# A change to a kernel

A Trainium2 kernel in raw Bass. Each change is traced through the code before it is run; then its result is given, and at the end why.

## The inputs

From the reference program:

~~~python
D_MODEL = 2048
BATCH = 1
SEQ = 256
DEPTH = 2
CHUNK = 64
EXPAND = 2
D_INNER = EXPAND * D_MODEL
HEAD_DIM = 128
N_HEADS = D_INNER // HEAD_DIM
N_LEFT_CHUNKS = 8
BAND = (N_LEFT_CHUNKS + 1) * CHUNK
REL_CLIP = 256
N_REL = 2 * REL_CLIP + 1
Q_BLOCK = 128
N_A_LAYERS = DEPTH // 2
N_B_LAYERS = DEPTH - N_A_LAYERS
EPS = 1e-6
NEG_INF = -1e30
N_META = 16
D_MIX = D_MODEL
CONV_W = D_MIX // 4
CONV_K = 31
HEAD_DIM_2 = 64
N_HEADS_2 = (D_MIX // 2) // HEAD_DIM_2
N_KV = 4
GROUP = N_HEADS_2 // N_KV
ATT_W = N_HEADS_2 * HEAD_DIM_2
KV_W = N_KV * HEAD_DIM_2
WINDOW = 128
BLOCK = 128
ROT_DIM = HEAD_DIM_2 // 4
ROPE_THETA = 500000.0
LRU_W = D_MIX // 4
LRU_HEADS = 8
LRU_HEAD_DIM = LRU_W // LRU_HEADS
LRU_CONV_K = 4
LRU_C = 8.0
IN_WIDTHS = (CONV_W, CONV_W, CONV_W,
             ATT_W, KV_W, KV_W, ATT_W,
             LRU_W, LRU_W)
IN_TOTAL = sum(IN_WIDTHS)
OUT_IN = CONV_W + ATT_W + LRU_W
LN_EPS = 1e-5
DEEPNORM_ALPHA = (2.0 * DEPTH) ** 0.25
NEG_INF_2 = -1e30
def setup_inputs(seed=0):
    out = dict(first_inputs(seed))
    for name, value in second_inputs(seed + 1).items():
        if name != "x":
            out[name + "_2"] = value
    return out
def setup_inputs(seed=0):
    import zlib
    import numpy as np
    out = dict(_drawn_inputs(seed))
    spreads = {}
    factors = {'a_norm': 8.0,
     'a_rel_bias': 8.0,
     'kv_norm': 8.0,
     'f_w': 2.912,
     'b_norm': 8.0,
     'final_norm': 2.888,
     'ln_in_g_2': 2.863,
     'conv_dw_b_2': 8.0,
     'conv_ln_g_2': 52.633,
     'conv_ln_b_2': 52.553,
     'conv_pw_b_2': 38.531,
     'attn_sinks_2': 48.367,
     'lru_conv_b_2': 8.0,
     'lru_ba_2': 200.0,
     'lru_bx_2': 64.0,
     'ln_in_b_2': 4.008}
    for name, (base, spread) in spreads.items():
        noise = np.random.default_rng([zlib.crc32(name.encode()), seed]).standard_normal(out[name].shape)
        drawn = base * np.exp(spread * noise) if base else spread * noise
        out[name] = __import__('jax').numpy.asarray(drawn.astype(out[name].dtype))
    for name, factor in factors.items():
        out[name] = (out[name] * factor).astype(out[name].dtype)
    return out
~~~

## The kernel

This version passes the check below. Parts that the changes do not touch are left out, as marked.

~~~python
from contextlib import ExitStack
import concourse.bass as bass
from concourse import mybir
import numpy as np
F32 = mybir.dt.float32
F32R = mybir.dt.float32r
ALU = mybir.AluOpType
ACT = mybir.ActivationFunctionType
AX_X = mybir.AxisListType.X
P = 128
D = 2048
KT = D // P
S = 256
META = 16
T = S + META
# ... lines 16 to 18 left out
UNIT_N = 256
PIECES = 4
PK = KT // PIECES
QKVG = 4
OUT_N = D // UNIT_N
# ... lines 24 to 29 left out
UNITS_ATT = QKVG * PAIRS
# ... lines 31 to 57 left out
def shape_constants():
# ... lines 59 to 69 left out
    meta = np.zeros((P, META), np.float32)
# ... lines 71 to 115 left out
        self.engine, self.sem, self.base, self.done = engine, sem, 0, 0
# ... lines 117 to 122 left out
VECTORS = ["a_norm", "b_norm", "kv_norm", "final_norm", "ln_in_g_2", "ln_in_b_2"]
def part_of(w, s, shape):
    return w[:, s, 0:1, :] if shape == "tile" else w[:, s, :, 0:P]
def build_program(nc, io, const_at):
    with ExitStack() as ctx:
        def sb(name, shape, dt=F32):
            return ctx.enter_context(nc.sbuf_tensor(name, shape, dt))
        def sem(name):
            return ctx.enter_context(nc.semaphore(name))
        w_raw = sb("w_raw", [P, PIECES, PK, UNIT_N])
        w_hi = sb("w_hi", [P, PIECES, PK, UNIT_N], F32R)
        w_lo = sb("w_lo", [P, PIECES, PK, UNIT_N], F32R)
        operand = sb("operand", [P, 4 * KT * T], F32R)
        x_res = sb("x_res", [P, KT, T])
        scratch = sb("scratch", [P, 17730])
        consts = sb("consts", [P, 2 * P])
        gains = sb("gains", [P, len(VECTORS) * KT])
        eps = sb("eps", [P, 2])
        proj = ctx.enter_context(nc.psum_tensor("proj", [P, 4, 512], F32))
        ps_s = ctx.enter_context(nc.psum_tensor("ps_s", [P, 2, 512], F32))
        ps_t = ctx.enter_context(nc.psum_tensor("ps_t", [P, 2, 512], F32))
        cum_dram = nc.dram_tensor("cumulative_log_forget", (HEADS, S), F32).ap()
        ident, ones = consts[:, 0:P], consts[:, P:2 * P]
        x1 = x_res[:, :, META:T]
# ... lines 147 to 152 left out
        q_t, k_t, v_t, g_t = qkvg
# ... lines 154 to 156 left out
        scores = one.take(2, 384)
        p_t = one.take(2, 384)
        v_tok = one.take(2, S)
# ... lines 160 to 162 left out
        rstd, rstd_column = norm_rstd[:, 0:S], norm_rstd[:, S:S + 2]
# ... lines 164 to 170 left out
        before = p_t.rearrange("p a b -> p (a b)")
# ... lines 172 to 222 left out
        ln_mu, ln_mean, ln_root, ln_rstd, ln_spare = (stats[:, n, :] for n in range(5))
        ln_sums = stats[:, 6:8, :]
        ln_sq = [stats[:, 8:12, :], stats[:, 12:16, :]]
        meta_in = scratch[0:META, 0:D]
# ... lines 227 to 231 left out
        pieces_split = sem("pieces_split")
        pieces_used = sem("pieces_used")
        half_copied = sem("half_copied")
        proj_free = sem("proj_free")
# ... lines 236 to 243 left out
        x_updated = sem("x_updated")
# ... lines 245 to 248 left out
        rstd_ready = sem("rstd_ready")
        scaled = sem("scaled")
# ... lines 251 to 269 left out
        exp_done = sem("exp_done")
        recip_ready = sem("recip_ready")
# ... lines 272 to 278 stand in the diff
        og_done = sem("og_done")
        og_hi = sem("og_hi")
        og_split = sem("og_split")
        dve_step = sem("dve_step")
        out_stored = sem("out_stored")
        meta_landed = sem("meta_landed")
# ... lines 285 to 290 stand in the diff
        rows_turned = sem("rows_turned")
        rows_copied = sem("rows_copied")
        ln_summable = sem("ln_summable")
        ln_summed = sem("ln_summed")
        ln_mu_ready = sem("ln_mu_ready")
        centred = sem("centred")
# ... lines 297 to 357 left out
        def gain(vector, k):
            column = VECTORS.index(vector) * KT + k
            return gains[:, column:column + 1]
# ... lines 361 to 363 left out
        def _(sp):
            def load_unit(unit, w, row0, column):
                for s in range(PIECES):
                    sp.wait_ge(pieces_split, unit * PIECES + s + 1)
                    rows = w[row0 + s * PK * P:row0 + (s + 1) * PK * P, :]
                    src = rows.rearrange("(k p) n -> p k n", p=P)[:, :, bass.ds(column, UNIT_N)]
                    sp.dma_start(w_raw[:, s], src).then_inc(raw_landed[s], 16)
# ... lines 371 to 375 left out
            def load_pair(phase, i, last):
                unit = UNIT0[phase] + QKVG * i
                n = pair0[phase] + i
                sp.wait_ge(bias_ready, n + 1)
# ... lines 380 to 384 left out
                sp.dma_start(bias_raw, src).then_inc(bias_landed, 16)
# ... lines 386 to 390 left out
            for phase in phases:
                if phase == "A":
                    load_unit(1, w_of[phase][1], 0, 0)
                else:
                    for c in (0, 1):
                        load_unit(UNIT0[phase] + c, w_of[phase][c], 0, 0)
                    sp.wait_ge(cum_copied, 1)
                    sp.dma_start(cum_dram, cum_row).then_inc(cum_stored, 16)
                    sp.wait_ge(cum_stored, 16)
# ... lines 400 to 402 left out
                with sp.Fori(0, OUT_N) as j:
                    for half in range(2):
                        load_unit(UNIT0[phase] + UNITS_ATT + 2 * j + half, w_out_of[phase], half * D, j * UNIT_N)
# ... lines 406 to 412 stand in the diff
                sp.dma_start(dst, io["shape_constants"][:, at:at + n]).then_inc(consts_2_in, 16)
            w_in = io["w_in_2"].rearrange("l d n -> (l d) n")
            w_out = io["w_out_2"].rearrange("l d n -> (l d) n")
            def load_rows(unit, w, row0, column, first=0):
                for s in range(PIECES):
                    sp.wait_ge(pieces_split, unit * PIECES + s + 1)
                    rows = w[bass.ds(row0 + (s + first) % PIECES * PK * P, PK * P), :]
                    src = rows.rearrange("(k p) n -> p k n", p=P)[:, :, bass.ds(column, UNIT_N)]
                    sp.dma_start(w_raw[:, s], src).then_inc(raw_landed[s], 16)
            with sp.Fori(0, DEPTH) as l:
                u0 = UNIT_2 + UNITS_2 * l
                sp.wait_ge(affine_act, 4 * l + 4)
                sp.wait_ge(affine_pool, 4 * l + 4)
# ... lines 426 to 441 left out
                for s in range(PIECES):
                    sp.wait_ge(pieces_split, (u0 + U_LRU) * PIECES + s + 1)
                    src = io["lru_blocks"][bass.ds(l, 1)].rearrange("a p t n -> p (a t) n")
                    sp.dma_start(w_raw[:, s, 0:1], src[:, s:s + 1, :]).then_inc(raw_landed[s], 16)
                load_columns(U_RGATE, COL["r_gate"], 2)
                for s in range(PIECES):
                    sp.wait_ge(pieces_split, (u0 + U_PW) * PIECES + s + 1)
                    src = io["conv_pw_w_2"][bass.ds(l, 1)].rearrange("a (k p) n -> p (a k) n", p=P)
                    sp.dma_start(w_raw[:, s, :, 0:P], src[:, :, s * P:(s + 1) * P]).then_inc(raw_landed[s], 16)
# ... lines 451 to 453 left out
            for c in range(4):
                for t in range(2):
                    sp.wait_ge(copied_out_dve if t == 0 else copied_out_act, c + 1)
                    sp.dma_start(io["out"][0, t * P:(t + 1) * P, c * 512:(c + 1) * 512],
                                 out_rows[:, t, c * 512:(c + 1) * 512]).then_inc(out_stored, 16)
            sp.wait_ge(out_stored, 16 * 8)
        @block.gpsimd
        def _(pool):
            pool.wait_ge(consts_in, 16 * 7)
            for phase in phases:
                if phase == "B":
                    pool.wait_ge(cum_copied, 1)
                with pool.Fori(0, PAIRS) as i:
# ... lines 467 to 470 left out
                    if phase == "B":
                        m = pool.tensor_copy(cum_pair, cum[:, :, bass.ds(2 * i, 2)]).then_inc(cum_picked, 1)
# ... lines 473 to 477 left out
                    else:
                        for t, cols, keys in ((0, slice(0, P), P), (1, slice(P, 384), S)):
                            m = pool.tensor_tensor(bias[:, :, cols], bias_raw[:, :, 0:keys],
                                                   cum_pair[:, t, :].unsqueeze(2).to_broadcast([P, 2, keys]), ALU.add)
                        m.then_inc(decay_ready, 1)
                        pool.wait_ge(decay_ready, i + 1)
# ... lines 484 to 497 stand in the diff
                    rows = slice(4 * c + 2, 4 * c + 4)
                    over_rows = [a[:, rows].unsqueeze(2).to_broadcast([P, 2, T]) for a in (g, b)]
                    pool.tensor_tensor(x_res[:, rows, :], x_res[:, rows, :], over_rows[0], ALU.mult).then_inc(affine_scaled, 1)
                    pool.wait_ge(affine_scaled, 4 * n + c + 1)
# ... lines 502 to 508 stand in the diff
                def divide_by_sums(i):
                    pool.wait_ge(recip_2_ready, PAIRS_2 * l + i + 1)
                    for rows, dst, part_sums, width in ((P, s2[:, :, 0:144], sums_2[:, 0, :], 144),
                                                        (P, s2[:, :, 146:418], sums_2[:, 1, :], T),
                                                        (META, sm[0:META, :, 0:META], sums_2[0:META, 2, :], META)):
# ... lines 514 to 517 left out
                pool.wait_ge(proj_free, OUTPUT_2 + OUTPUTS_2 * l + U_RX + 1 + 3)
# ... lines 519 to 532 left out
                pool.wait_ge(proj_free, OUTPUT_2 + OUTPUTS_2 * l + O_LRU + 3 + 3)
# ... lines 534 to 537 left out
        def _(act):
            act.sem_inc(s_added, 1)
            act.sem_inc(o_2_taken, 1)
            def split_hi(unit, s):
                piece = unit * PIECES + s
                act.wait_ge(raw_landed[s], 16 * unit + 16)
                act.wait_ge(pieces_used, piece + 1)
                act.activation(w_hi[:, s], w_raw[:, s], ACT.Copy).then_inc(hi_ready, 1)
            def copy_half(last_unit, output, bank):
# ... lines 547 to 552 stand in the diff
            def h_his(vector, dst, pairs):
                for pair_of_tiles in pairs:
                    for k in (2 * pair_of_tiles, 2 * pair_of_tiles + 1):
                        m = act.activation(dst[:, k, 0:S], x1[:, k, :], ACT.Identity, scale=gain(vector, k))
# ... lines 557 to 560 left out
            act.dma_start(vec_rows[0:len(VECTORS) * KT, :], io["norm_rows"]).then_inc(early_in, 16)
# ... lines 562 to 568 left out
            for j in range(KT // 2):
# ... lines 570 to 575 left out
                act.activation(squares, x1[:, 2 * j:2 * j + 2, :], ACT.Square).then_inc(squared, 1)
# ... lines 577 to 579 left out
            act.activation(fw_hi[:], fw, ACT.Copy).then_inc(fw_hi_ready, 1)
            def gated_hi(og0, c):
                act.wait_ge(og_done, og0 + 2 * c + 3)
                act.activation(gated[:, 4 * c:4 * c + 4, 0:S], og[:, 4 * c:4 * c + 4, :], ACT.Copy).then_inc(og_hi, 1)
            def pair(phase, i, last):
                n = pair0[phase] + i
                unit = UNIT0[phase] + QKVG * i
                output = OUTPUT0[phase] + QKVG * i
                for s in range(PIECES):
                    split_hi(unit + 2, s)
# ... lines 590 to 596 stand in the diff
                for h in range(2):
                    for t, (a, b) in enumerate(((0, P), (P, 384))):
                        act.activation(scores[:, h, a:b], scores[:, h, a:b], ACT.Exp, bias=row_max[:, t, h:h + 1],
# ... lines 600 to 603 left out
                    gated_hi(pair0[phase], 0)
                    gated_hi(pair0[phase], 1)
# ... lines 606 to 612 stand in the diff
                        split_hi(unit + 5, s)
                    copy_half(unit + 4, output + 4, 0)
            for phase in phases:
                r = phases.index(phase)
                if phase == "B":
                    h_his("b_norm", h_q, range(0, 4))
                root_of(r)
                if phase == "B":
                    h_his("b_norm", h_q, range(4, 8))
                    act.wait_ge(gate_exp_in, 1)
                    act.activation(gate_t, gate_u, ACT.Exp, scale=-1.0).then_inc(gate_exp, 1)
# ... lines 624 to 629 stand in the diff
                unit = UNIT0[phase] + UNITS_ATT
                og0 = pair0[phase]
# ... lines 632 to 635 left out
                def out_update(phase, j, bank, last=False):
                    unit = UNIT0[phase] + UNITS_ATT + 2 * j
                    output = OUTPUT0[phase] + UNITS_ATT + j
                    copy_half(unit + 1, output, bank)
                    act.wait_ge(x_updated, 8 * phases.index(phase) + j + 1)
                    if last and phase == "A":
                        h_his("kv_norm", h_kv, (7,))
                    act.activation(squares, x1[:, bass.ds(2 * j, 2), :], ACT.Square).then_inc(squared, 1)
# ... lines 644 to 656 left out
                if phase == "A":
                    act.wait_ge(pieces_used, PIECES * (u + 2))
                for s in range(PIECES):
                    if phase == "A":
                        h_his("kv_norm", h_kv, (2 * s, 2 * s + 1) if s < 3 else (6,))
# ... lines 662 to 670 stand in the diff
                        act.wait_ge(ln_sq_used, 4 * n + c - 1)
                    act.activation(ln_sq[c % 2], x_res[:, 4 * c:4 * c + 4, :], ACT.Square).then_inc(ln_squared, 1)
                act.wait_ge(ln_mean_ready, n + 1)
                act.activation(ln_root, ln_mean, ACT.Sqrt).then_inc(ln_root_ready, 1)
                def affine(c):
                    act.wait_ge(ln_scaled, 4 * n + c + 1)
                    for k in (4 * c, 4 * c + 1):
                        m = act.activation(x_res[:, k, :], x_res[:, k, :], ACT.Identity, scale=g[:, k:k + 1], bias=b[:, k:k + 1])
                    m.then_inc(affine_act, 1)
                affine(0)
                for c in range(4):
                    if c < 3:
                        affine(c + 1)
                    act.wait_ge(affine_act, 4 * n + c + 1)
# ... lines 685 to 691 stand in the diff
                act.activation(dst, proj[:, 2 * bank:2 * bank + 2, 0:T], ACT.Copy, scale=scale).then_inc(proj_free, 1)
            def hi_of(dst, src):
                act.activation(dst, src, ACT.Copy).then_inc(y_hi_ready, 1)
            with act.Fori(0, DEPTH) as l:
                u0 = UNIT_2 + UNITS_2 * l
                o0 = OUTPUT_2 + OUTPUTS_2 * l
                for j in range(4):
                    for s in range(PIECES):
                        split_hi(u0 + j + 1, s)
                    if j == 0:
                        act.wait_ge(exp_lam_in, l + 1)
                        act.activation(small[:, 1, :], small[:, 0, :], ACT.Exp, scale=-1.0).then_inc(exp_lam, 1)
                    copy_output(u0 + j, o0 + j, j % 2, slots[:, 2 * j:2 * j + 2, :], 0.5)
                act.wait_ge(proj_free, o0 + 4 + 2)
# ... lines 706 to 722 left out
                def split_part_hi(unit, s, shape):
                    act.wait_ge(raw_landed[s], 16 * unit + 16)
                    act.wait_ge(pieces_used, unit * PIECES + s + 1)
                    act.activation(part_of(w_hi, s, shape), part_of(w_raw, s, shape), ACT.Copy).then_inc(hi_ready, 1)
                def copy_turned(i):
                    act.wait_ge(turned_2, PAIRS_2 * l + i + 1)
                    act.activation(pt2, ps_t[:, :, 0:384], ACT.Copy).then_inc(pt2_ready, 1)
                def copy_head_outputs(i):
                    act.wait_ge(o_2_done, PAIRS_2 * l + i + 1)
                    act.activation(att[:, i, :], ps_t[:, 0, 0:T], ACT.Copy).then_inc(o_2_taken, 1)
                for i in range(PAIRS_2):
                    j = U_RX + i
                    u, o = u0 + j, o0 + j
                    if i == 7:
                        act.wait_ge(c_summed, l + 1)
                        act.wait_ge(rc_tap, 8 * l + 8)
                        act.activation(c_stat[:, 0, :], ps_s[:, 0, 0:T], ACT.Copy, scale=1.0 / CONV_D).then_inc(c_mu_ready, 1)
# ... lines 740 to 767 left out
                for t in range(CT):
                    split_hi(u0 + U_RGATE, t)
                    act.wait_ge(proj_free, o0 + O_LRU + t + 2)
                    bank = t % 2
# ... lines 772 to 805 left out
                for s in range(PIECES):
                    split_hi(u + 1, s)
                    act.wait_ge(proj_free, o + s + 2)
                    act.activation(conv[:, s, :], proj[:, 2 * (s % 2), 0:T], ACT.Identity,
                                   bias=vec[:, VEC["conv_pw_b"] + s:VEC["conv_pw_b"] + s + 1]).then_inc(proj_free, 1)
# ... lines 811 to 832 left out
        def _(pe):
            pe.sem_inc(pieces_used, PIECES)
            def multiply(unit, bank, rhs, first=True, last=True, chunk_wait=None):
                for s in range(PIECES):
                    pe.wait_ge(pieces_split, unit * PIECES + s + 1 + PIECES)
                    if chunk_wait is not None:
                        chunk_wait(s)
                    for kk in range(PK):
                        k = s * PK + kk
                        for t in range(2):
                            cols = slice(t * P, (t + 1) * P)
                            end = k == KT - 1
                            pe.matmul(proj[:, 2 * bank + t, :], w_hi[:, s, kk, cols], rhs[:, k, :],
                                      start=first and k == 0, stop=False)
# ... lines 847 to 852 stand in the diff
                pe.matmul(ps_t[:, 0, 0:S], ones, sumsq[:, 1, :], start=False, stop=True)
                for t in range(2):
                    for a in range(2):
                        m = pe.matmul(ps_t[:, 1, t:t + 1], sumsq[:, a, t * P:(t + 1) * P], ones[:, 0:1], start=a == 0, stop=a == 1)
                m.then_inc(norm_summed, 1)
            pe.wait_ge(early_in, 16 * 2)
            pe.transpose(ps_s[:, 0, 0:len(VECTORS) * KT], vec_rows[0:len(VECTORS) * KT, :],
                         ident[0:len(VECTORS) * KT, 0:len(VECTORS) * KT]).then_inc(vec_turned, 1)
# ... lines 861 to 871 left out
            def pair(phase, i, last):
                n = pair0[phase] + i
                unit = UNIT0[phase] + QKVG * i
                output = OUTPUT0[phase] + QKVG * i
                other = h_q if phase == "A" else h_kv
# ... lines 877 to 897 stand in the diff
                    multiply(unit + 4, 0, h_q)
# ... lines 899 to 905 stand in the diff
                m.then_inc(o_done, 1)
            def gates():
                pe.wait_ge(fw_split, 1)
                for k in range(KT):
                    if k % 2 == 0:
                        pe.wait_ge(h_split, KT // 2 + k // 2 + 1)
                    for t in range(2):
                        hi = h_kv[:, k, t * P:(t + 1) * P]
                        lo = h_kv[:, k, S + t * P:S + (t + 1) * P]
                        out = ps_s[:, t, 0:HEADS]
                        pe.matmul(out, hi, fw_hi[:, k, :], start=k == 0, stop=False)
# ... lines 917 to 922 stand in the diff
                pe.matmul(ps_s[:, 0, HEADS:2 * HEADS], ones, gate[:, 0, :], start=True, stop=False)
                pe.matmul(ps_s[:, 0, HEADS:2 * HEADS], tri, gate[:, 1, :], start=False, stop=True)
                pe.matmul(ps_s[0:HEADS, 1, 0:P], gate[:, 0, :], tri, start=True, stop=True)
                pe.matmul(ps_s[0:HEADS, 1, P:S], gate[:, 0, :], ones, start=True, stop=False)
                pe.matmul(ps_s[0:HEADS, 1, P:S], gate[:, 1, :], tri, start=False, stop=True).then_inc(cum_done, 1)
            for phase in phases:
# ... lines 929 to 934 left out
                pe.wait_ge(proj_free, OUTPUT0[phase] + 1)
# ... lines 936 to 940 left out
                multiply(UNIT0[phase], 0, h_q, chunk_wait=first_wait)
                if phase == "B":
                    running_sums()
# ... lines 944 to 950 stand in the diff
                        if s == 1:
# ... lines 952 to 979 stand in the diff
                pe.matmul(out, w_hi[:, s, kk, cols], lo, start=False, stop=False)
                return pe.matmul(out, w_lo[:, s, kk, cols], hi, start=False, stop=last)
            def multiply_piece(unit, bank, s, hi, lo, chunk_wait=None):
                pe.wait_ge(pieces_split, unit * PIECES + s + 1 + PIECES)
                if chunk_wait is not None:
# ... lines 985 to 989 left out
                m.then_inc(pieces_used, 1)
            def multiply_2(unit, output, bank, hi, lo, chunk_wait=None, after=()):
                pe.wait_ge(proj_free, output + 1)
                for s in range(PIECES):
                    multiply_piece(unit, bank, s, hi, lo, chunk_wait)
# ... lines 995 to 997 left out
            with pe.Fori(0, DEPTH) as l:
# ... lines 999 to 1011 left out
                def spread_keys(r):
                    pe.wait_ge(proj_free, o0 + U_K + 3)
# ... lines 1014 to 1020 left out
                def turn_values():
                    pe.wait_ge(k_spread_ready, KV_HEADS * l + 4)
                    pe.wait_ge(proj_free, o0 + U_V + 3)
# ... lines 1024 to 1028 left out
                def exchange_queries(r, banks):
                    pe.wait_ge(proj_free, o0 + U_Q + r + 3)
# ... lines 1031 to 1124 left out
            for c in range(4):
                pe.wait_ge(affine_act, 4 * DEPTH + c + 1)
                pe.wait_ge(affine_pool, 4 * DEPTH + c + 1)
                for t in range(2):
                    bank = (2 * c + t) % 4
# ... lines 1130 to 1136 left out
        def _(dve):
# ... lines 1138 to 1148 left out
            def take_scaled(output, bank, dst, scale=1.0):
                take_output(output, bank, dst)
                dve.wait_ge(proj_free, output + 3)
                dve.scalar_tensor_tensor(dst, dst, scale, rstd.unsqueeze(1).to_broadcast([P, 2, S]), ALU.mult, ALU.mult)\
                   .then_inc(scaled, 1)
# ... lines 1154 to 1161 left out
            def reciprocal_of_root(n):
                dve.wait_ge(root_ready, n + 1)
                step(dve.reciprocal(norm_rstd, norm_root))
                refine(norm_rstd, norm_mean, norm_spare).then_inc(rstd_ready, 1)
                dve.wait_ge(rstd_ready, n + 1)
            def h_los(first, vector, dst, pairs):
                for pair_of_tiles in pairs:
                    dve.wait_ge(h_hi, first + pair_of_tiles + 1)
# ... lines 1170 to 1179 left out
            dve.tensor_copy(gains[:], ps_s[:, 0, 0:len(VECTORS) * KT]).then_inc(vec_copied, 1)
# ... lines 1181 to 1198 left out
            def gated_lo(r, c):
                dve.wait_ge(og_hi, 8 * r + c + 1)
                chunk = slice(4 * c, 4 * c + 4)
# ... lines 1202 to 1204 left out
            dve.tensor_tensor(fw_lo[:], fw, fw_hi[:].bitcast(F32), ALU.subtract).then_inc(fw_split, 1)
            def pair(phase, i, last):
                n = pair0[phase] + i
                unit = UNIT0[phase] + QKVG * i
                output = OUTPUT0[phase] + QKVG * i
                for s in range(PIECES):
                    split_lo(unit + 2, s)
# ... lines 1212 to 1218 stand in the diff
                split_lo(unit + 4, 0)
                dve.wait_ge(s_added, n + 2)
                dve.tensor_reduce(row_max[:, 0, :], scores[:, :, 0:P], AX_X, ALU.max)
                dve.tensor_reduce(row_max[:, 1, :], scores[:, :, P:384], AX_X, ALU.max).then_inc(maxed, 1)
# ... lines 1223 to 1228 left out
                for h in range(2):
                    for t, (a, b) in enumerate(((0, P), (P, 384))):
                        m = dve.tensor_scalar(scores[:, h, a:b], scores[:, h, a:b], row_sum[:, t, h:h + 1], None, ALU.mult)
                m.then_inc(p_ready, 1)
                split_lo(unit + 4, 2)
                split_lo(unit + 4, 3)
                if last:
# ... lines 1236 to 1243 stand in the diff
                dve.scalar_tensor_tensor(tanh_g, tanh_g, 1.0, g_t, ALU.add, ALU.mult).then_inc(silu_ready, 1)
                if not last:
# ... lines 1246 to 1249 left out
            def gate_heads(n, head):
                dve.wait_ge(o_done, n + 1)
                dve.wait_ge(silu_ready, n + 1)
                dve.tensor_tensor(og[:, bass.ds(head, 2), :], ps_s[:, :, 0:S], tanh_g, ALU.mult).then_inc(og_done, 1)
# ... lines 1254 to 1271 left out
            def copy_sums():
                dve.wait_ge(cum_done, 1)
                dve.tensor_copy(cum, ps_s[:, 0, 0:2 * HEADS].rearrange("p (t h) -> p t h", t=2))
                dve.tensor_scalar(cum_row, ps_s[0:HEADS, 1, 0:S], -1.0, None, ALU.mult).then_inc(cum_copied, 1)
            for phase in phases:
# ... lines 1277 to 1303 left out
                def out_update(j, bank, last=False):
                    output = OUTPUT0[phase] + UNITS_ATT + j
                    take_output(output, bank, v_t)
# ... lines 1307 to 1316 stand in the diff
                        j = 2 * m + 1 + jj
                        u = unit + 2 * j
# ... lines 1319 to 1325 left out
                    split_lo(u + 1, s)
                for s in range(PIECES):
# ... lines 1328 to 1356 stand in the diff
                step(dve.reciprocal(ln_rstd, ln_root))
                step(refine(ln_rstd, ln_mean, ln_spare))
                def scale(c):
                    chunk = x_res[:, 4 * c:4 * c + 4, :]
                    dve.tensor_tensor(chunk, chunk, over(ln_rstd, 4), ALU.mult).then_inc(ln_scaled, 1)
                scale(0)
                scale(1)
                for c in range(4):
                    if c < 2:
                        scale(c + 2)
                    rows = slice(4 * c, 4 * c + 4)
# ... lines 1368 to 1374 stand in the diff
                dve.wait_ge(hi_ready, unit * PIECES + s + 1)
                dve.tensor_tensor(part_of(w_lo, s, shape), part_of(w_raw, s, shape), part_of(w_hi, s, shape).bitcast(F32),
                                  ALU.subtract).then_inc(pieces_split, 1)
            def lo_of(count, chunk, src):
# ... lines 1379 to 1386 left out
            with dve.Fori(0, DEPTH) as l:
# ... lines 1388 to 1565 left out
                def mixed(j, bank):
                    unit = u0 + U_OUT + j
                    output = o0 + O_OUT + j
# ... lines 1569 to 1616 left out
~~~

## The check

Each version is built for the chip and then run in the instruction-level simulator with its race detector on. The run must end, and the outputs must be finite and agree with the reference within bounds. A version can fail by a data race, a semaphore race, a deadlock, NaN or inf, wrong values, a read of memory that it has not written, or a refusal by the build. The simulator fills memory that was never written with NaN and refuses most reads of bytes that still belong to an earlier tile.

## Change 1, to the kernel above

~~~diff
--- before.py
+++ after.py
@@ -272,7 +272,6 @@
         p_ready = sem("p_ready")
         turned = sem("turned")
         pt_ready = sem("pt_ready")
-        v_tok_ready = sem("v_tok_ready")
         tanh_done = sem("tanh_done")
         silu_ready = sem("silu_ready")
         o_done = sem("o_done")
@@ -285,6 +284,9 @@
         meta_turned = sem("meta_turned")
         meta_copied = sem("meta_copied")
         final_scaled = sem("final_scaled")
+        gain_summed = sem("gain_summed")
+        ln_mu_raw = sem("ln_mu_raw")
+        final_chunk = sem("final_chunk")
         x_normed = sem("x_normed")
         consts_2_in = sem("consts_2_in")
         rows_landed = sem("rows_landed")
@@ -406,7 +408,8 @@
             sp.wait_ge(og_split, 16)
             sp.dma_start(meta_in, io["meta_tokens_2"]).then_inc(meta_landed, 16)
             load_unit(UNIT_2, io["w_in_2"][0], 0, COL["val"])
-            sp.wait_ge(x_normed, 2)
+            sp.wait_ge(x_normed, 1)
+            sp.wait_ge(final_scaled, 6)
             for dst, name in ((mask_2, "mask_2"), (cos, "cos"), (sin, "sin"), (perm, "perm"),
                               (spread.rearrange("p a b -> p (a b)"), "spread")):
                 at, n = const_at[name]
@@ -484,14 +487,13 @@
                         m = pool.tensor_tensor(bias, bias, mask.unsqueeze(1).to_broadcast([P, 2, 384]), ALU.add)
                     m.then_inc(bias_ready, 1)
             pool.wait_ge(rstd_ready, 3)
-            mine = range(2, KT, 3)
-            for k in mine:
-                m = pool.tensor_tensor(x1[:, k, :], x1[:, k, :], rstd, ALU.mult)
-            m.then_inc(final_scaled, 1)
-            pool.wait_ge(final_scaled, 1)
-            for k in mine:
-                m = pool.tensor_scalar(x1[:, k, :], x1[:, k, :], gain("final_norm", k), None, ALU.mult)
-            m.then_inc(x_normed, 1)
+            for c in (1, 2, 3):
+                k = 4 * c + 3
+                pool.tensor_tensor(x1[:, k, :], x1[:, k, :], rstd, ALU.mult).then_inc(final_scaled, 1)
+                pool.wait_ge(final_scaled, 2 * c - 1)
+                pool.tensor_tensor(x1[:, k, :], x1[:, k, :], gain("final_norm", k).to_broadcast([P, S]), ALU.mult)\
+                    .then_inc(final_scaled, 1)
+            pool.wait_ge(final_scaled, 6)
             def affine_half(n, g, b):
                 for c in range(4):
                     pool.wait_ge(ln_scaled, 4 * n + c + 1)
@@ -502,7 +504,7 @@
                     pool.tensor_tensor(x_res[:, rows, :], x_res[:, rows, :], over_rows[1], ALU.add).then_inc(affine_pool, 1)
             g, b = (gains[:, VECTORS.index(v) * KT:(VECTORS.index(v) + 1) * KT] for v in ("ln_in_g_2", "ln_in_b_2"))
             affine_half(0, g, b)
-            pool.wait_ge(x_normed, 2)
+            pool.wait_ge(x_normed, 1)
             pool.memset(r_pad[:, :, 0:3], 0.0)
             pool.memset(c_pad[:, :, 0:TAPS - 1], 0.0).then_inc(pads_ready, 1)
             with pool.Fori(0, DEPTH) as l:
@@ -547,6 +549,12 @@
                 act.wait_ge(pieces_used, PIECES * (last_unit + 2))
                 act.wait_ge(proj_free, output + 2)
                 act.activation(part, proj[:, 2 * bank:2 * bank + 2, S:512], ACT.Copy).then_inc(half_copied, 1)
+            def take_values(last_unit, output, bank):
+                act.wait_ge(pieces_used, PIECES * (last_unit + 2))
+                for t in range(2):
+                    act.activation(v_tok[:, :, t * P:(t + 1) * P],
+                                   proj[:, 2 * bank + t, 0:S].rearrange("p (h d) -> p h d", h=2), ACT.Copy,
+                                   scale=rstd_column[:, t:t + 1]).then_inc((half_copied, proj_free)[t], 1)
             def root_of(n):
                 act.wait_ge(mean_ready, n + 1)
                 act.activation(norm_root, norm_mean, ACT.Sqrt).then_inc(root_ready, 1)
@@ -590,7 +598,8 @@
                 copy_half(unit + 1, output + 1, 1)
                 for s in range(PIECES):
                     split_hi(unit + 3, s)
-                copy_half(unit + 2, output + 2, 0)
+                act.wait_ge(scaled, 3 * n + 2)
+                take_values(unit + 2, output + 2, 0)
                 split_hi(unit + 4, 0)
                 split_hi(unit + 4, 1)
                 act.wait_ge(negmax_ready, n + 1)
@@ -606,7 +615,7 @@
                 copy_half(unit + 3, output + 3, 1)
                 act.wait_ge(turned, n + 1)
                 act.activation(p_t, ps_t[:, :, 0:384], ACT.Copy).then_inc(pt_ready, 1)
-                act.wait_ge(scaled, QKVG * n + 4)
+                act.wait_ge(scaled, 3 * n + 3)
                 act.activation(tanh_g, g_t, ACT.Tanh).then_inc(tanh_done, 1)
                 if not last:
                     for s in range(PIECES):
@@ -624,6 +633,7 @@
                 for s in range(PIECES):
                     split_hi(UNIT0[phase] + 1, s)
                 copy_half(UNIT0[phase], OUTPUT0[phase], 0)
+                act.wait_ge(rstd_ready, r + 1)
                 with act.Fori(0, PAIRS - 1) as i:
                     pair(phase, i, False)
                 pair(phase, PAIRS - 1, True)
@@ -662,9 +672,12 @@
                     split_hi(u + 2, s)
                 out_update(phase, j, 1, last=True)
             root_of(2)
-            def layer_norm(n, g, b):
+            def layer_norm(n, g, b, first=False):
                 act.wait_ge(ln_summed, n + 1)
-                act.activation(ln_mu, ps_t[:, 0, 0:T], ACT.Copy, scale=1.0 / D).then_inc(ln_mu_ready, 1)
+                if first:
+                    act.activation(ln_mu, ps_s[:, 1, 0:T], ACT.Copy, scale=1.0 / D).then_inc(ln_mu_raw, 1)
+                else:
+                    act.activation(ln_mu, ps_t[:, 0, 0:T], ACT.Copy, scale=1.0 / D).then_inc(ln_mu_ready, 1)
                 for c in range(4):
                     act.wait_ge(centred, 4 * n + c + 1)
                     if c >= 2:
@@ -685,7 +698,7 @@
                     act.wait_ge(affine_pool, 4 * n + c + 1)
                     act.activation(in_hi[:, 4 * c:4 * c + 4, :], x_res[:, 4 * c:4 * c + 4, :], ACT.Copy).then_inc(in_hi_ready, 1)
             g, b = (gains[:, VECTORS.index(v) * KT:(VECTORS.index(v) + 1) * KT] for v in ("ln_in_g_2", "ln_in_b_2"))
-            layer_norm(0, g, b)
+            layer_norm(0, g, b, first=True)
             def copy_output(unit, output, bank, dst, scale=1.0):
                 act.wait_ge(pieces_used, PIECES * (unit + 2))
                 act.wait_ge(proj_free, output + 2)
@@ -847,6 +860,19 @@
                             m = pe.matmul(proj[:, 2 * bank + t, 0:S], w_lo[:, s, kk, cols], rhs[:, k, 0:S],
                                           start=False, stop=last and end)
                     m.then_inc(pieces_used, 1)
+            def multiply_values(unit, bank, operand_kv):
+                for s in range(PIECES):
+                    pe.wait_ge(pieces_split, unit * PIECES + s + 1 + PIECES)
+                    for kk in range(PK):
+                        k = s * PK + kk
+                        for t in range(2):
+                            out = proj[:, 2 * bank + t, 0:UNIT_N]
+                            hi = operand_kv[:, k, t * P:(t + 1) * P]
+                            lo = operand_kv[:, k, S + t * P:S + (t + 1) * P]
+                            pe.matmul(out, hi, w_hi[:, s, kk, :], start=k == 0, stop=False)
+                            pe.matmul(out, hi, w_lo[:, s, kk, :], start=False, stop=False)
+                            m = pe.matmul(out, lo, w_hi[:, s, kk, :], start=False, stop=k == KT - 1)
+                    m.then_inc(pieces_used, 1)
             def norm_sum(n, ready):
                 pe.wait_ge(sumsq_ready, ready)
                 pe.matmul(ps_t[:, 0, 0:S], ones, sumsq[:, 0, :], start=True, stop=False)
@@ -877,21 +903,18 @@
                 pe.wait_ge(proj_free, output + 2)
                 multiply(unit + 1, 1, other)
                 pe.wait_ge(proj_free, output + 3)
-                multiply(unit + 2, 0, other)
-                pe.wait_ge(scaled, QKVG * n + 2)
+                multiply_values(unit + 2, 0, other)
+                pe.wait_ge(scaled, 3 * n + 2)
                 pe.wait_ge(og_done, n + 1)
                 for h in range(2):
                     pe.matmul(ps_s[:, h, 0:P], q_t[:, h, 0:P], k_t[:, h, 0:P], start=True, stop=True)
                     m = pe.matmul(ps_s[:, h, P:384], q_t[:, h, P:S], k_t[:, h, :], start=True, stop=True)
                 m.then_inc(scores_done, 1)
                 multiply(unit + 3, 1, h_q)
-                pe.wait_ge(scaled, QKVG * n + 3)
                 pe.wait_ge(p_ready, n + 1)
                 for h in range(2):
                     for c in range(3):
-                        pe.transpose(ps_t[:, h, c * P:(c + 1) * P], scores[:, h, (0, P, 2 * P)[c]:(0, P, 2 * P)[c] + P], ident)
-                    for t in range(2):
-                        m = pe.transpose(ps_s[:, h, t * P:(t + 1) * P], v_t[:, h, t * P:(t + 1) * P], ident)
+                        m = pe.transpose(ps_t[:, h, c * P:(c + 1) * P], scores[:, h, (0, P, 2 * P)[c]:(0, P, 2 * P)[c] + P], ident)
                 m.then_inc(turned, 1)
                 if not last:
                     pe.wait_ge(proj_free, output + 5)
@@ -899,7 +922,6 @@
                     values(n)
             def values(n):
                 pe.wait_ge(pt_ready, n + 1)
-                pe.wait_ge(v_tok_ready, n + 1)
                 for h in range(2):
                     pe.matmul(ps_s[:, h, 0:S], v_tok[:, h, 0:P], p_t[:, h, 0:S], start=True, stop=False)
                     m = pe.matmul(ps_s[:, h, P:S], v_tok[:, h, P:S], p_t[:, h, S:384], start=False, stop=True)
@@ -917,6 +939,11 @@
                         pe.matmul(out, hi, fw_lo[:, k, :], start=False, stop=False)
                         m = pe.matmul(out, lo, fw_hi[:, k, :], start=False, stop=k == KT - 1)
                 m.then_inc(z_done, 1)
+            def turn_meta():
+                pe.wait_ge(meta_landed, 16)
+                for k in range(KT):
+                    m = pe.transpose(ps_s[:, 0, k * META:(k + 1) * META], meta_in[:, k * P:(k + 1) * P], ident[0:META, 0:META])
+                m.then_inc(meta_turned, 1)
             def running_sums():
                 pe.wait_ge(logf_ready, 1)
                 pe.matmul(ps_s[:, 0, 0:HEADS], tri, gate[:, 0, :], start=True, stop=True)
@@ -944,7 +971,7 @@
                 with pe.Fori(0, PAIRS - 1) as i:
                     pair(phase, i, False)
                 pair(phase, PAIRS - 1, True)
-                def halves(j, bank, peeled=False):
+                def halves(j, bank, peeled=False, meta=False):
                     unit = UNIT0[phase] + UNITS_ATT + 2 * j
                     pe.wait_ge(proj_free, OUTPUT0[phase] + UNITS_ATT + j + 1)
                     def first_wait(s):
@@ -952,28 +979,31 @@
                             values(pair0[phase] + PAIRS - 1)
                         pe.wait_ge(og_split, 8 * r + s + 1)
                     multiply(unit, bank, gated[:, 0:KT], last=False, chunk_wait=first_wait if peeled else None)
+                    if meta:
+                        turn_meta()
                     wait = (lambda s: pe.wait_ge(og_split, 8 * r + 4 + s + 1)) if peeled else None
                     multiply(unit + 1, bank, gated[:, KT:2 * KT], first=False, chunk_wait=wait)
                 halves(0, 0, peeled=True)
                 with pe.Fori(0, (OUT_N - 2) // 2) as m:
                     for jj in range(2):
                         halves(2 * m + 1 + jj, (1 + jj) % 2)
-                halves(OUT_N - 1, 1)
+                halves(OUT_N - 1, 1, meta=phase == "B")
             norm_sum(2, 24)
-            pe.wait_ge(meta_landed, 16)
-            for k in range(KT):
-                m = pe.transpose(ps_s[:, 0, k * META:(k + 1) * META], meta_in[:, k * P:(k + 1) * P], ident[0:META, 0:META])
-            m.then_inc(meta_turned, 1)
+            pe.wait_ge(ln_summable, 1)
+            pe.wait_ge(gain_summed, OUT_N + 1)
+            pe.matmul(ps_s[:, 1, 0:T], ones, ln_sums[:, 0, :], start=True, stop=False)
+            pe.matmul(ps_s[:, 1, 0:T], ones, ln_sums[:, 1, :], start=False, stop=True).then_inc(ln_summed, 1)
             def layer_norm_sums(n, summable):
-                pe.wait_ge(ln_summable, summable)
-                pe.matmul(ps_t[:, 0, 0:T], ones, ln_sums[:, 0, :], start=True, stop=False)
-                pe.matmul(ps_t[:, 0, 0:T], ones, ln_sums[:, 1, :], start=False, stop=True).then_inc(ln_summed, 1)
+                if summable is not None:
+                    pe.wait_ge(ln_summable, summable)
+                    pe.matmul(ps_t[:, 0, 0:T], ones, ln_sums[:, 0, :], start=True, stop=False)
+                    pe.matmul(ps_t[:, 0, 0:T], ones, ln_sums[:, 1, :], start=False, stop=True).then_inc(ln_summed, 1)
                 for c in range(4):
                     pe.wait_ge(ln_squared, 4 * n + c + 1)
                     for k in range(4):
                         m = pe.matmul(ps_t[:, 1, 0:T], ones, ln_sq[c % 2][:, k, :], start=c + k == 0, stop=c + k == 6)
                     m.then_inc(ln_sq_used, 1)
-            layer_norm_sums(0, 1)
+            layer_norm_sums(0, None)
             def products(bank, t, s, kk, cols, hi, lo, first, last):
                 out = proj[:, 2 * bank + t, 0:T]
                 pe.matmul(out, w_hi[:, s, kk, cols], hi, start=first, stop=False)
@@ -1212,7 +1242,6 @@
                 take_scaled(output + 1, 1, k_t)
                 for s in range(PIECES):
                     split_lo(unit + 3, s)
-                take_scaled(output + 2, 0, v_t)
                 dve.wait_ge(scores_done, n + 1)
                 dve.wait_ge(bias_ready, n + 2)
                 dve.tensor_tensor(scores, ps_s[:, :, 0:384], bias, ALU.add).then_inc(s_added, 1)
@@ -1236,8 +1265,6 @@
                     gated_lo(phases.index(phase), 0)
                     gated_lo(phases.index(phase), 1)
                 take_scaled(output + 3, 1, g_t, scale=0.5)
-                dve.wait_ge(turned, n + 1)
-                dve.tensor_copy(v_tok, ps_s[:, :, 0:S]).then_inc(v_tok_ready, 1)
                 if not last:
                     split_lo(unit + 5, 0)
                 dve.wait_ge(tanh_done, n + 1)
@@ -1307,10 +1334,21 @@
                     dve.wait_ge(proj_free, output + 3)
                     xs = x1[:, bass.ds(2 * j, 2), :]
                     dve.tensor_tensor(xs, xs, v_t, ALU.add).then_inc(x_updated, 1)
+                    if phase == "B":
+                        dve.wait_ge(x_updated, 8 * r + j + 1)
+                        dve.wait_ge(gain_summed, j + 1)
+                        for t in range(2):
+                            column = VECTORS.index("final_norm") * KT + 2 * j + t
+                            m = dve.scalar_tensor_tensor(ln_sums[:, t:t + 1, META:T], x1[:, bass.ds(2 * j + t, 1), :],
+                                                         gains[:, bass.ds(column, 1)], ln_sums[:, t:t + 1, META:T],
+                                                         ALU.mult, ALU.add)
+                        m.then_inc(gain_summed, 1)
                     if not last:
                         dve.wait_ge(squared, 8 * (r + 1) + j + 1)
                         dve.tensor_tensor(sumsq, sumsq, squares, ALU.add).then_inc(sumsq_ready, 1)
                 step(dve.memset(sumsq, 0.0))
+                if phase == "B":
+                    dve.memset(ln_sums, 0.0).then_inc(gain_summed, 1)
                 out_update(0, 0)
                 with dve.Fori(0, (OUT_N - 2) // 2) as m:
                     for jj in range(2):
@@ -1328,29 +1366,48 @@
                     if phase == "A":
                         h_los(KT // 2, "kv_norm", h_kv, (2 * s, 2 * s + 1) if s < 3 else (6,))
                     split_lo(u + 2, s)
+                if phase == "B":
+                    dve.wait_ge(meta_turned, 1)
+                    dve.tensor_copy(x_res[:, :, 0:META], ps_s[:, 0, 0:KT * META].rearrange("p (k m) -> p k m", m=META))\
+                       .then_inc(meta_copied, 1)
+                    dve.wait_ge(meta_copied, 1)
+                    dve.tensor_reduce(ln_sums[:, 0, 0:META], x_res[:, :, 0:META].rearrange("p k t -> p t k"), AX_X, ALU.add)\
+                       .then_inc(ln_summable, 1)
                 out_update(j, 1, last=True)
             dve.wait_ge(squared, 24)
             dve.tensor_tensor(sumsq, sumsq, squares, ALU.add).then_inc(sumsq_ready, 1)
             mean_squares(2)
             reciprocal_of_root(2)
-            for k in range(KT):
-                if k % 3 != 2:
-                    m = dve.scalar_tensor_tensor(x1[:, k, :], x1[:, k, :], gain("final_norm", k), rstd, ALU.mult, ALU.mult)
-            m.then_inc(x_normed, 1)
-            dve.wait_ge(meta_turned, 1)
-            dve.tensor_copy(x_res[:, :, 0:META], ps_s[:, 0, 0:KT * META].rearrange("p (k m) -> p k m", m=META))\
-               .then_inc(meta_copied, 1)
-            dve.wait_ge(meta_copied, 1)
-            dve.wait_ge(x_normed, 2)
-            dve.memset(ln_sums[:, 1, :], 0.0)
-            dve.tensor_reduce(ln_sums[:, 0, :], x_res.rearrange("p k t -> p t k"), AX_X, ALU.add).then_inc(ln_summable, 1)
             def over(row, n):
                 return row.unsqueeze(1).to_broadcast([P, n, T])
-            def layer_norm(n):
-                dve.wait_ge(ln_mu_ready, n + 1)
-                for c in range(4):
-                    chunk = x_res[:, 4 * c:4 * c + 4, :]
-                    dve.tensor_tensor(chunk, chunk, over(ln_mu, 4), ALU.subtract).then_inc(centred, 1)
+            def centre(c):
+                chunk = x_res[:, 4 * c:4 * c + 4, :]
+                dve.tensor_tensor(chunk, chunk, over(ln_mu, 4), ALU.subtract).then_inc(centred, 1)
+            def final_norm(c):
+                for k in range(4 * c, 4 * c + (3 if c else 4)):
+                    m = dve.scalar_tensor_tensor(x1[:, k, :], x1[:, k, :], gain("final_norm", k), rstd, ALU.mult, ALU.mult)
+                m.then_inc(final_chunk, 1)
+                if c == 3:
+                    dve.wait_ge(final_chunk, 4)
+                    dve.sem_inc(x_normed, 1)
+            def layer_norm(n, first=False):
+                if first:
+                    dve.wait_ge(ln_mu_raw, 1)
+                    dve.tensor_tensor(ln_mu[:, META:T], ln_mu[:, META:T], rstd, ALU.mult).then_inc(ln_mu_ready, 1)
+                    final_norm(0)
+                    final_norm(1)
+                    dve.wait_ge(ln_mu_ready, 1)
+                    for c in range(4):
+                        if c < 2:
+                            final_norm(c + 2)
+                        dve.wait_ge(final_chunk, c + 1)
+                        if c:
+                            dve.wait_ge(final_scaled, 2 * c)
+                        centre(c)
+                else:
+                    dve.wait_ge(ln_mu_ready, n + 1)
+                    for c in range(4):
+                        centre(c)
                 dve.wait_ge(ln_sq_used, 4 * n + 4)
                 dve.tensor_scalar(ln_mean, ps_t[:, 1, 0:T], 1.0 / D, LN_EPS, ALU.mult, ALU.add).then_inc(ln_mean_ready, 1)
                 dve.wait_ge(ln_root_ready, n + 1)
@@ -1368,7 +1425,7 @@
                     dve.wait_ge(in_hi_ready, 4 * n + c + 1)
                     dve.tensor_tensor(in_lo[:, rows, :], x_res[:, rows, :], in_hi[:, rows, :].bitcast(F32), ALU.subtract)\
                        .then_inc(in_split, 1)
-            layer_norm(0)
+            layer_norm(0, first=True)
             steps_before = step.base + step.done
             LAYER_STEPS = 52
             def split_part_lo(unit, s, shape):
~~~

### Trace

1. Hunks, in diff order.
 - Semaphores: `v_tok_ready` removed; `gain_summed`, `ln_mu_raw`, `final_chunk` added.
 - SP: constants wait `x_normed` 1 and `final_scaled` 6 instead of `x_normed` 2.
 - Pool: final norm of tiles 7, 11, 15 only, six `final_scaled` increments; the pads wait `x_normed` 1.
 - ACT: `take_values` replaces `copy_half` for V; `scaled` becomes 3 per pair; a `rstd_ready` wait; the first layer norm reads `ps_s[:, 1]`.
 - PE: `multiply_values` gives V token-major; V transposes removed; `turn_meta` moves into the last phase-B `halves`; first sums go to `ps_s[:, 1]`.
 - DVE: no V scaling or `v_tok` copy; `ln_sums` accumulated in `out_update`; META copy and reduce moved earlier; `final_norm` interleaved with `centre`.

2. V shapes. `pe.matmul(out, hi, w_hi[:, s, kk, :], ...)` has stationary [128, 128 tokens] and moving [128, 256], so `out` is 128 tokens × 256 columns in one bank, 1 KiB. Three products (hi·hi, hi·lo, lo·hi) match `multiply`. Each bank 0 and 1 has one start at k = 0 and one stop at k = 15. `"p (h d) -> p h d"` with h=2 puts head h, token block t into `v_tok[:, h, t*P:(t+1)*P]`, which is the layout `values` reads. The scale `rstd_column[:, t:t+1]` is per token, and tokens are the partitions now, so the factor is the right one. ScalarE reads fp32 PSUM and takes a [P,1] scale pointer: legal.

3. Is `rstd_column` written in time? It is columns S:S+2 of `norm_rstd`; `reciprocal_of_root` writes the whole of it and `refine(...)` increments `rstd_ready`; `norm_sum` supplies the column sums. ACT waits `rstd_ready, r + 1`. Closed.

4. Counts of `half_copied` and `proj_free`. Formerly V gave one of each (ACT, then DVE). `(half_copied, proj_free)[t]` still gives one of each. After output o, `proj_free` is o+3. ACT's wait `scaled, 3 * n + 2` follows `take_scaled(output + 1)`, so `proj_free` is already output+4, and the V increment makes output+5. `copy_half(unit + 3, output + 3, 1)` waits output+5; DVE's later increment depends on that copy's `half_copied`. No two engines can swap increments. PE's next bank-0 use waits `proj_free, output + 5`; the last pair's successor `halves(0, ...)` waits the same number.

5. `scaled` per pair: q, k, g. For n=0: 1, 2, 3; for n=1: 4, 5, 6. The waits 3n+2 (scores) and 3n+3 (tanh) fit.

6. `v_tok` hazards. Could ACT overwrite it while `values(n-1)` reads? PE issues `values(n-1)` before pair n's `multiply_values`, and matmuls complete in program order; ACT waits `pieces_used` of that unit. For the read, `values` waits `pt_ready`, from an ACT copy later in the strict FIFO than `take_values`, and PE has also passed `proj_free` output+5.

7. Removed waits. DVE lost `turned, n + 1`, which guarded the V transposes in `ps_s`; those are gone. `scores` is next rewritten after `scores_done` of n+1, later on PE than the transposes. `ps_s` is rewritten by `values` after `p_ready`, which follows `s_added` work on DVE. PE lost `scaled 4n+3`, needed only for `v_t`.

8. Deadlock over V? DVE reaches `take_scaled(output + 1)` before `split_lo(unit + 3)`; ACT's `copy_half(unit + 1)` precedes its `scaled` wait. PE's `multiply_values` needs only unit+2 splits and `proj_free` output+3. No cycle.

9. `turn_meta` in the last `halves`: PE waits `meta_landed`. SP issues the loads of both last units, which need only earlier pieces split, then the META load after `og_split` 16, already reached at j=0. DVE waits `meta_turned` after `split_lo(u + 2, s)`, which needs the second half's pieces, later on PE. The PE path does not wait on that. `ps_s` bank 0 is free since `og_split` follows `gate_heads`.

10. Running sum. The memset makes `gain_summed` 1; j=0 waits 1 and leaves 2; j=3 waits 4; j=7 waits 8 and leaves 9. PE waits `OUT_N + 1` = 9. `x_updated` 8r+j+1 runs 9 to 16. Even tiles go to row 0, odd to row 1, shapes [P,1,256]. META columns: row 1 stays 0, row 0 gets the reduce, waited by `ln_summable` 1. The mean of real tokens is rstd·Σ gain·x / D; DVE multiplies `ln_mu[:, META:T]` by `rstd`. Values agree.

11. Could the early `ln_sums` memset hit something live? `stats` is placed in left-out lines, as are the last `gated_lo` calls. `meta_in` is in `scratch`. The overlap cannot be decided from the printed lines.

12. First layer norm. `final_norm(0)` covers 0–3; the others 4c to 4c+2; Pool covers 4c+3: all 16 tiles. Pool: increments 1, wait 1, 2; 3, wait 3, 4; 5, wait 5, 6. `centre(c)` waits `final_chunk` c+1 and `final_scaled` 2c: 2, 4, 6. `final_norm(3)` runs in trip c=1, before `centre(1)`; its wait 4 is then reachable. `centre` runs after `ln_mu_ready` 1; later layers' ACT increments follow it.

13. Pool writes x1 after `rstd_ready` 3, which follows the gain sums on DVE and `squared` 24. SP's constants wait `x_normed` (after the `rstd` multiplies on DVE) and `final_scaled` 6 (Pool's reads), so both readers of `rstd` are covered. `ps_t[:, 1]` is rewritten only after `ln_squared`, well after DVE's norm read. `ps_s[:, 1]` is read by ACT after `ln_summed`.

14. No fault follows from the printed lines. The riskiest new access is ACT's write of `v_tok` against PE's reads, closed by `act.wait_ge(pieces_used, PIECES * (last_unit + 2))` and `pe.wait_ge(pt_ready, n + 1)`. The remaining doubt is the placement of `ln_sums`. The forecast is that this version passes.

Verdict before the run: it passes the check (chance of passing: 79 in 100).

### Result

The version passed the check.

## Why change 1 passed

A near version failed with a semaphore race:

~~~text
SemaphoreRace: Activation (I-1619) increments semaphore 108:proj_free from 4 to 5 and is not ordered after DVE (I-9999)'s wait for it >= 4, which can be met by DVE (I-9995) (incremented it to 4) and also by this update: on hardware the wait may pass after either.
~~~

From that version to this one:

~~~diff
--- before.py
+++ after.py
@@ -599,4 +599,5 @@
                 for s in range(PIECES):
                     split_hi(unit + 3, s)
+                act.wait_ge(scaled, 3 * n + 2)
                 take_values(unit + 2, output + 2, 0)
                 split_hi(unit + 4, 0)
~~~

The place most easily broken is the counter `proj_free`, because V's last increment moved from DVE to ACT: `take_values` increments it at t=1 through `(half_copied, proj_free)[t]`. K's increment, which comes just before, stays with DVE in `take_scaled(output + 1, 1, k_t)`.

That call contains `dve.wait_ge(proj_free, output + 3)`, which is `output + 4` in the pair's own numbering. Only afterwards does the multiply increment `scaled`. Over q and k, `scaled` reaches 3n+2. ACT's `act.wait_ge(scaled, 3 * n + 2)` therefore places V's increment after K's increment and after DVE's wait on it.

The near version differs by that one line. Without it, ACT waits for V's pieces through `pieces_used`, and PE's V product needs only `proj_free` at `output + 3`. No printed line then orders ACT behind DVE's K wait, or behind the K increment that this wait counts. The message says this: Activation raises `proj_free` from 4 to 5 while DVE's wait for >= 4 can be met by either increment. The instructions are likely `take_values` at t=1 and the first pair's K wait, which fits a first output number of 0.

The deciding rule is that an increment which could also meet a wait must be ordered after that wait or after the increments that the wait counted; the message reports the missing order after the wait. Neither version's behaviour on a chip is shown (not run).

The trace in hindsight. The forecast was right. Step 4 decided it: `scaled, 3 * n + 2` puts V's increment, to output+5, after K's output+4. Step 5 recounts correctly: 1, 2, 3, then 4, 5, 6.

Step 14 names the `v_tok` write as the riskiest access; the near version shows it was the counter that step 4 had closed. Step 4's half about DVE's later increment rests on the body of `take_output`, which is left out. Step 11 leaves the placement of `ln_sums` open for the same reason; the pass settles that only for the simulator.

To carry over. When a change moves one increment of a shared counting semaphore to another engine, check, for every earlier wait that the new increment could also meet, that the increment is ordered after the wait or after the increments that the wait counts, and not only that the totals agree.
